# A change to a kernel

A Trainium2 kernel in raw Bass. Each change is traced through the code before it is run; then its result is given, and at the end why.

## The inputs

From the reference program:

~~~python
D_MODEL = 1024
BATCH = 1
SEQ = 512
DEPTH = 2
CHUNK = 64
Q_BLOCK = 128
HEAD_DIM = 64
N_HEADS_DIFF = 4
DIFF_V_DIM = 2 * HEAD_DIM
N_HEADS_SB = 8
N_HEADS_FOX = 8
W_DIFF = N_HEADS_DIFF * DIFF_V_DIM
W_SB = N_HEADS_SB * HEAD_DIM
W_FOX = N_HEADS_FOX * HEAD_DIM
D_MIX = W_DIFF + W_SB + W_FOX
ROT_DIM = HEAD_DIM // 4
ROPE_THETA = 500000.0
NORM_EPS = 1e-6
IN_SPLITS = [W_DIFF, W_DIFF, W_DIFF, W_DIFF,
             W_SB, W_SB, W_SB, W_SB,
             W_FOX, W_FOX, W_FOX, W_FOX,
             N_HEADS_FOX]
D_IN = sum(IN_SPLITS)
GRID_W = 64
CTX_LEN = 256
N_MIXERS = 4
EPS = 1e-6
NEG_INF = -1e30
F32 = jnp.float32
HY_ORDER = 2
HY_SHORT = 3
HY_EMB = 33
HY_FFN = 64
HY_FAST_DECAY = 0.3
HY_SLOW_DECAY = 1.5
HY_TARGET = 1e-2
HY_SHIFT = 0.05
SW_HQ = 16
SW_HKV = 4
SW_REP = SW_HQ // SW_HKV
SW_HD = 64
SW_WINDOW = 128
SW_BLOCK = SW_WINDOW
ROPE_BASE = 10000.0
GD_H = 8
GD_DK = 128
GD_DV = 128
GD_QK = GD_H * GD_DK
GD_V = GD_H * GD_DV
GD_CONV = 3
GD_CHUNK = 64
def setup_inputs(seed=0):
    out = dict(first_inputs(seed))
    for name, value in second_inputs(seed + 1).items():
        if name != "x":
            out[name + "_2"] = value
    return out
def setup_inputs(seed=0):
    import zlib
    import numpy as np
    out = dict(_drawn_inputs(seed))
    spreads = {}
    factors = {'diff_subln': 3.566,
     'ctx_2': 4.753,
     'ada_b_2': 3.944,
     'norm1_w_2': 8.0,
     'norm2_w_2': 39.707,
     'final_norm_w_2': 8.675,
     'hy_b_in_2': 7.938,
     'hy_short_b_2': 7.566,
     'hy_ffn_b1_2': 5.915,
     'hy_ffn_b2_2': 4.331,
     'hy_sin_freq_2': 8.0,
     'hy_b_out_2': 64.0,
     'sw_sink_2': 8.0}
    for name, (base, spread) in spreads.items():
        noise = np.random.default_rng([zlib.crc32(name.encode()), seed]).standard_normal(out[name].shape)
        drawn = base * np.exp(spread * noise) if base else spread * noise
        out[name] = jnp.asarray(drawn.astype(out[name].dtype))
    for name, factor in factors.items():
        out[name] = (out[name] * factor).astype(out[name].dtype)
    return out
~~~

## The kernel

This version passes the check below. Parts that the changes do not touch are left out, as marked.

~~~python
from contextlib import ExitStack
import math
import numpy as np
import concourse.bass as bass
from concourse import mybir
F32 = mybir.dt.float32
BF16 = mybir.dt.bfloat16
ALU = mybir.AluOpType
ACT = mybir.ActivationFunctionType
AX_X = mybir.AxisListType.X
P = 128
D = 1024
KD = D // P
T = 512
TC = 256
# ... lines 16 to 28 left out
    at = 0
# ... lines 30 to 53 left out
    two = lambda a: np.concatenate([a, a], axis=0)
    blk = lambda a: np.block([[a, np.zeros_like(a)], [np.zeros_like(a), a]]).astype(np.float32)
    c["rope"] = np.concatenate([two(rc), two(rs), blk(perm)], axis=1)
    row = np.repeat(np.arange(T // 64, dtype=np.float32), 64)
# ... lines 58 to 79 left out
        tt = np.linspace(0.0, 1.0, L, dtype=np.float32)[:, None]
# ... lines 81 to 96 left out
class Map:
    def __init__(self, at=0):
        self.at = at
    def take(self, n):
        a = self.at
        self.at += n
        return a
# ... lines 104 to 107 left out
        self.last = None
        self.phase = 0
        self.loop = None
    def mark(self, sem=None):
        sem = sem or f"{self.name}_step"
        self.counts[sem] = self.counts.get(sem, 0) + 1
        self.last = (self.sems[sem], self.counts[sem])
        return self.sems[sem]
# ... lines 116 to 118 left out
        self.last = None
# ... lines 120 to 131 left out
    first, last = A.sems["_range"]
# ... lines 133 to 135 left out
    return sum(1 for x in who[:t + 1] if x == who[t])
# ... lines 137 to 144 left out
def build(nc, a, out):
    with ExitStack() as ctx:
        S = {}
# ... lines 148 to 162 left out
        ID_, ON_, GV_, LV_, LS_, MOD_ = (total.take(P), total.take(P), total.take(N_GV), total.take(N_LV),
                                         total.take(DEPTH * N_LV), total.take(2 * 96))
        MISC_ = total.take(96)
        SC_ = total.take(KD * 32)
        IDB_ = total.take(64)
# ... lines 168 to 170 left out
        ps = ctx.enter_context(nc.psum_tensor("ps", [P, 8, 512], F32))
        def v(at, *dims, p=P, p0=0):
            n = int(np.prod(dims))
            x = M[p0:p0 + p, at:at + n]
            if len(dims) == 2:
                x = x.rearrange("p (a b) -> p a b", b=dims[1])
            if len(dims) == 3:
                x = x.rearrange("p (a b c) -> p a b c", b=dims[1], c=dims[2])
            return x
# ... lines 180 to 185 left out
        IDENT, ONES = v(ID_, P), v(ON_, P)
        MISC = v(MISC_, 96)
# ... lines 188 to 190 left out
        IDB = half_words(IDB_, P)
# ... lines 192 to 200 left out
        block = ctx.enter_context(nc.Block())
        eps_col = MISC[:, 0:1]
        one_col = MISC[:, 1:2]
        mm = nc.tensor.matmul
        tr = nc.tensor.transpose
        act = nc.scalar.activation
        tt, ts, stt = nc.vector.tensor_tensor, nc.vector.tensor_scalar, nc.vector.scalar_tensor_tensor
# ... lines 208 to 268 left out
        def act_norm(A, src, sq, rs, n, bank, turn):
# ... lines 270 to 272 left out
            act(rs, ps[:, bank, 0:n], ACT.Sqrt, bias=eps_col, scale=1.0 / D).then_inc(A.mark("rstd"), 1)
# ... lines 274 to 310 left out
        SMALL = MISC[:, 32:96]
# ... lines 312 to 316 left out
        def pe_hyb_proj(A, st):
            A.e.wait_ge(S["rstd"], 1)
            for j in range(len(HK)):
# ... lines 320 to 347 left out
                if j % 4 == 3:
# ... lines 349 to 351 left out
                    if c == 8:
                        A.e.wait_ge(S["m_ready"], 1)
# ... lines 354 to 367 left out
        def dve_mod_cols(A, l, c):
            A.e.wait_ge(S["k_ready"], c + 1)
            nc.vector.transpose(MTURN, ps[:, 4 + c % 2, :]).then_inc(A.mark("m_ready"), 1)
            A.e.wait_ge(*A.last)
            dst = v(MOD_, DEPTH, 96)[:, bass.ds(l, 1), 32 * c:32 * c + 32].rearrange("p o (a b) -> p (o a) b", b=2)
            tt(dst, MTURN.rearrange("p (a b) -> p a b", b=32)[:, :, 0:2],
               lv("ada_b", 16 * c, 16).unsqueeze(2).to_broadcast([P, 16, 2]), ALU.add).then_inc(A.mark(), 1)
        SQ = v(QT_, KD, 512)
        RS = v(TMP_, 512)
        def act_hyb_proj(A, l):
            e = A.e
            act(RS, ps[:, 7, :], ACT.Sqrt, bias=eps_col, scale=1.0 / D).then_inc(A.mark("rstd"), 1)
# ... lines 380 to 384 left out
            for j in range(len(HK)):
# ... lines 386 to 390 left out
                if j == 35:
                    A.e.wait_ge(S["d_ready"], 1)
                    act(SMALL[:, 2:4], ps[:, 7, 0:2], ACT.Exp).then_inc(A.mark("a_ready"), 1)
                if j == 11:
                    FT = SMALLROW
                    A.e.wait_ge(S["b_ready"], 1)
                    act(FT[1], FT[1], ACT.Exp, scale=-1.0).then_inc(A.mark(), 1)
                    A.e.wait_ge(*A.last)
                    act(FT[1], FT[1], ACT.Ln, bias=MISC[0:8, 1:2]).then_inc(A.mark("c_ready"), 1)
            A.e.wait_ge(S["const_in"], 48)
            end_phase(A)
        def dve_forget_arguments(A):
            FT = SMALLROW
            A.e.wait_ge(S["f_ready"], 1)
            ts(FT[0], ps[0:8, 7, :], lv("f_bias", p=8), None, ALU.add).then_inc(A.mark(), 1)
# ... lines 406 to 411 left out
        def dve_forget_sums(A):
# ... lines 413 to 416 left out
            tt(HOT, IDENT[:, 0:8], IDENT[:, 32:40], ALU.add).then_inc(A.mark(), 1)
            A.e.wait_ge(*A.last)
            tt(HOT, HOT, IDENT[:, 64:72], ALU.add).then_inc(A.mark(), 1)
# ... lines 420 to 476 left out
        def dve_rope(A, r):
# ... lines 478 to 483 left out
            tt(x, x, RT, ALU.add).then_inc(A.mark(), 1)
# ... lines 485 to 495 left out
        def pe_attn(A):
            for s in range(len(UN) + LAG):
                if s < len(UN):
                    kind, pair, i = UN[s]
                    if s >= 2:
                        A.e.wait_ge(S["probs"], s - 1)
# ... lines 502 to 512 left out
                    m.then_inc(A.mark("scores"), 1)
                if s >= LAG:
# ... lines 515 to 517 left out
                    if done > 0:
                        A.e.wait_ge(S["turned_out"], done)
                    A.e.wait_ge(S["weights"], u + 1)
                    lo = 512 - (i + 1) * P if kind == 1 else 0
# ... lines 522 to 525 left out
                    m.then_inc(A.mark("turned"), 1)
# ... lines 527 to 530 left out
        def pe_pv(A, hh):
            kind, pair = HEADS[hh]
            A.e.wait_ge(S["turned_out"], NQ * (hh + 1))
# ... lines 534 to 536 left out
            wide = P if kind == 0 else 64
# ... lines 538 to 542 left out
            m.then_inc(A.mark("o_full"), 1)
        def act_attn(A):
            mxn = 0
            for s in range(len(UN) + LAG):
                if s < len(UN):
# ... lines 548 to 551 left out
                    if s >= 4:
                        A.e.wait_ge(S["turned"], s - 3)
                    if kind == 1:
                        A.e.wait_ge(S["scores"], s + 1)
                        act(pset[:, :, 512 - kw:512], ps[:, b0:b0 + 2, 0:kw], ACT.Sigmoid, scale=-1.0).then_inc(A.mark("probs"), 1)
                    else:
                        mxn += 1
                        A.e.wait_ge(S["maxima"], mxn)
                        for c in range(2):
                            at = 2 * (s % 4) + c
                            act(pset[:, c, 0:kw], ps[:, b0 + c, 0:kw], ACT.Exp, bias=SMALL[:, 16 + at:17 + at],
                                accum_out=SMALL[:, 32 + at:33 + at]).then_inc(A.mark("probs" if c else None), 1)
                if s >= LAG:
# ... lines 565 to 567 left out
                    A.e.wait_ge(S["turned"], u + 1)
                    if i == 0 and hh >= 2:
                        A.e.wait_ge(S["o_full"], hh if hh == 4 else hh - 1)
# ... lines 571 to 573 left out
                    act(dst, src, ACT.Copy).then_inc(A.mark("turned_out"), 1)
            end_phase(A)
        def dve_attn(A):
            def evac_o(hh):
                kind, pair = HEADS[hh]
                A.e.wait_ge(S["o_full"], hh + 1)
                if kind == 0:
                    nc.vector.tensor_copy(QT[:, pair, :], ps[:, 6 + hh % 2, :]).then_inc(A.mark("o_out"), 1)
                else:
                    g = GT[:, 4 * kind + pair, :]
                    tt(g, ps[:, 6 + hh % 2, :], g, ALU.mult).then_inc(A.mark("o_out"), 1)
# ... lines 585 to 587 left out
            for s in range(len(UN) + LAG + 1):
                if s < len(UN):
                    kind, pair, i = UN[s]
                    kw = (i + 1) * P
                    if kind != 1:
                        at = 16 + 2 * (s % 4)
                        A.e.wait_ge(S["scores"], s + 1)
                        nc.vector.tensor_reduce(SMALL[:, at:at + 2], ps[:, 2 * (s % 2):2 * (s % 2) + 2, 0:kw], AX_X, ALU.max,
                                                negate=True).then_inc(A.mark("maxima"), 1)
                if 1 <= s <= len(UN):
# ... lines 598 to 603 left out
                    A.e.wait_ge(S["probs"], u + 1)
# ... lines 605 to 612 left out
                    else:
# ... lines 614 to 616 left out
                        if kind == 0:
# ... lines 618 to 621 left out
                            stt(p0, p0, inv[:, 0:1], p1, ALU.mult, ALU.add).then_inc(A.mark("weights"), 1)
# ... lines 623 to 674 left out
        def act_hyb_out(A):
            for h in range(4):
                act(SQS[:, h, :], QT[:, h, :], ACT.Square).then_inc(A.mark("squares"), 1)
            for h in range(4):
                A.e.wait_ge(S["stat"], h + 1)
                act(RSH[:, h, :], ps[:, h, :], ACT.Sqrt, bias=eps_col, scale=1.0 / P).then_inc(A.mark("rstd"), 1)
# ... lines 681 to 684 left out
            act(RS, ps[:, 0, :], ACT.Sqrt, bias=eps_col, scale=1.0 / D).then_inc(A.mark("rstd"), 1)
# ... lines 686 to 689 left out
        def dve_hyb_out(A):
# ... lines 691 to 699 left out
            for k in range(KD):
                stt(YS[:, k, :], YS[:, k, :], lv("g_post", k), RS, ALU.mult, ALU.mult).then_inc(A.mark(), 1)
                scaled = A.last
                if k:
                    tt(XT[:, k - 1, :], XT[:, k - 1, :], YS[:, k - 1, :], ALU.add).then_inc(A.mark("b_ready"), 1)
                A.e.wait_ge(*scaled)
            tt(XT[:, KD - 1, :], XT[:, KD - 1, :], YS[:, KD - 1, :], ALU.add).then_inc(A.mark("b_ready"), 1)
# ... lines 707 to 709 left out
        def act_mod_norm(A, n, sq, rs, layer, which, turn, bank=7):
            L, X, H = side(n)
            act_norm(A, X, sq, rs, L, bank, turn)
            for k in range(KD):
                A.e.wait_ge(S["scaled"], (turn - 1) * KD + k + 1)
                act(H[:, k, :], H[:, k, :], ACT.Identity, bias=mod(layer, which, k, n)).then_inc(A.mark("h_ready"), 1)
        def dve_mod_norm(A, n, sq, rs, layer, which, norm, turn):
            L, X, H = side(n)
# ... lines 718 to 720 left out
            stt(g, sc, 1.0, gv(norm, layer * KD, KD), ALU.add, ALU.mult).then_inc(A.mark(), 1)
# ... lines 722 to 762 left out
        def load_filter_out(e, sem, n):
            c, o = UNITS[n]
            for d in range(2):
                lo = o * 2048 + d * 1024 + c * 512
                e.dma_start(v(W3_, 512, p=64, p0=64 * d), a["hy_ffn_w3_2"][:, lo:lo + 512]).then_inc(sem, 16)
            e.dma_start(FB, a["hy_filter_bias_2"][o:o + 1, c * 512:(c + 1) * 512]).then_inc(sem, 16)
        def pe_filter(A, y, j, m, bank):
            r = 64 * (m % 2)
            lo = j * P
# ... lines 772 to 775 left out
        def dve_filter(A, y, n, j, done, bank, biased=None):
# ... lines 777 to 780 left out
            if j == 0:
                A.e.wait_ge(*A.last)
                tt(y.HE[0:1, 0, 0, :], y.HE[0:1, 0, 0, :], FB, ALU.add).then_inc(A.mark(biased), 1)
        def dve_filter_fold(A, y, j, half):
# ... lines 785 to 787 left out
            if half == 0:
                tt(x0, ra, rb, ALU.add).then_inc(A.mark(), 1)
                tt(x1, ra, rb, ALU.subtract).then_inc(A.mark(), 1)
                A.e.wait_ge(*A.last)
                tt(ra, rc, rd, ALU.add).then_inc(A.mark(), 1)
                tt(rb, rc, rd, ALU.subtract).then_inc(A.mark(), 1)
            else:
                tt(rc, x0, ra, ALU.add).then_inc(A.mark(), 1)
                tt(rd, x0, ra, ALU.subtract).then_inc(A.mark(), 1)
                A.e.wait_ge(*A.last)
                tt(ra, x1, rb, ALU.add).then_inc(A.mark(), 1)
                tt(rb, x1, rb, ALU.subtract).then_inc(A.mark("filter_folded"), 1)
        def act_hy_a(A, y):
# ... lines 801 to 812 left out
            for j in range(24):
# ... lines 814 to 818 left out
                act(y.UT[j % 2][:, 1:L + 1], ps[:, j % 4, 0:L], ACT.Identity, bias=gv("hy_b_in", j)).then_inc(A.mark("act_out"), 1)
# ... lines 820 to 824 left out
        def pe_hy_a(A, y, st):
# ... lines 826 to 830 left out
            for j in range(24):
# ... lines 832 to 846 left out
                for t in range(y.ne):
                    if j == FILTER_AT[t]:
                        if t == 0:
                            A.e.wait_ge(S["const_in"], 16 * 9)
                            A.e.wait_ge(S["i_ready"], 1)
# ... lines 852 to 865 left out
        def dve_hy_a(A, y):
            L = y.L
            dve_mod_norm(A, y.n, v(KS_, KD, L), v(y.Q_, L), 0, 0, "norm1", 1)
            for r in range(2):
# ... lines 870 to 873 left out
                ts(x, src, gv("ffn_b1" if r == 0 else "ffn_b2", p=rows), gv("freq", r, p=rows), ALU.add, ALU.mult).then_inc(A.mark(), 1)
                A.e.wait_ge(*A.last)
                ts(n, x, 1 / TWO_PI, MAGIC, ALU.mult, ALU.add).then_inc(A.mark(), 1)
                A.e.wait_ge(*A.last)
                ts(n, n, -MAGIC, None, ALU.add).then_inc(A.mark(), 1)
                A.e.wait_ge(*A.last)
                stt(x, n, -PI2_HI, x, ALU.mult, ALU.add).then_inc(A.mark(), 1)
                A.e.wait_ge(*A.last)
                stt(x, n, -PI2_LO, x, ALU.mult, ALU.add).then_inc(A.mark(), 1)
# ... lines 883 to 887 left out
            nc.vector.tensor_copy(y.HR, y.H2[:, ::-1]).then_inc(A.mark("i_ready"), 1)
# ... lines 889 to 892 left out
            for j in range(24):
                u, o = y.UT[j % 2], y.U3[:, j, :]
                A.e.wait_ge(S["act_out"], j + 1)
                ts(o, u[:, 1:L + 1], gv("hy_sw", 24 + j), gv("hy_sb", j), ALU.mult, ALU.add).then_inc(A.mark(), 1)
                A.e.wait_ge(*A.last)
                stt(o, u[:, 0:L], gv("hy_sw", j), o, ALU.mult, ALU.add).then_inc(A.mark(), 1)
                A.e.wait_ge(*A.last)
                stt(o, u[:, 2:L + 2], gv("hy_sw", 48 + j), o, ALU.mult, ALU.add).then_inc(A.mark("dve_out"), 1)
# ... lines 901 to 907 left out
        def pe_hy_b(A, y, st):
            ne = y.ne
            def spectrum(n):
# ... lines 911 to 913 left out
                if n:
                    A.e.wait_ge(S["turned_out"], 2 * ne * n)
# ... lines 916 to 931 left out
            def turn(n):
# ... lines 933 to 937 left out
                for j in range(2 * ne):
                    for b in range(4):
                        m = tr(ps[:, j, b * P:(b + 1) * P], y.FOLD[:, j // ne, b, j % ne * P:(j % ne + 1) * P], IDENT)
                    m.then_inc(A.mark("turned"), 1)
            def data(n):
                c, o = UNITS[n]
                A.e.wait_ge(S["turned_out"], 2 * ne * (n + 1))
# ... lines 945 to 956 left out
            def inverse(n):
                KS = y.KS[n % 2]
                for b in range(4):
# ... lines 960 to 975 left out
                    m.then_inc(A.mark("o_full"), 1)
# ... lines 977 to 988 left out
        def act_hy_b(A, y):
            ne = y.ne
            load_filter_out(A.e, S["filter_in"], 1)
            for n in range(-1, LAST + 1):
                if n < LAST:
                    KS = y.KS[(n + 1) % 2]
                    if n >= 1:
                        A.e.wait_ge(S["o_full"], 4 * n)
# ... lines 997 to 1005 left out
                    for j in range(2 * ne):
                        A.e.wait_ge(S["turned"], 2 * ne * (n + 1) + j + 1)
                        act(y.natural(c)[:, j, :], ps[:, j, :], ACT.Copy).then_inc(A.mark("turned_out"), 1)
                if n >= 0:
                    for b in range(4):
                        A.e.wait_ge(S["o_full"], 4 * n + b + 1)
# ... lines 1012 to 1016 left out
        def dve_hy_b(A, y):
            ne, L, H = y.ne, y.L, y.H
            def products(n):
# ... lines 1020 to 1022 left out
                for i in range(2 * ne):
# ... lines 1024 to 1033 left out
                    if i == 0:
                        tt(ki, q[2], q[3], ALU.add).then_inc(A.mark(), 1)
# ... lines 1036 to 1038 left out
                    else:
                        tt(ki, q[2], q[3], ALU.add).then_inc(A.mark("d_ready"), 1)
                    A.e.wait_ge(*A.last)
            def fold(n):
                c = UNITS[n][0]
                for b in range(4):
                    u = y.U3[:, 4 * c + b, :]
                    tt(y.FOLD[:, 0, b, :], u[:, 0:H], u[:, H:L][:, ::-1], ALU.add).then_inc(A.mark(), 1)
# ... lines 1047 to 1052 left out
            def gate(n, b):
# ... lines 1054 to 1057 left out
                tt(z[:, 0:H], pa[:, 1:H + 1], pb[:, 1:H + 1], ALU.add).then_inc(A.mark(), 1)
# ... lines 1059 to 1061 left out
            for n in range(-1, LAST + 1):
# ... lines 1063 to 1068 left out
                if n < 0:
                    A.e.wait_ge(S["turned"], 2 * ne)
# ... lines 1071 to 1091 left out
        def dve_proj_out(A, n, tmp, layer, bias):
            L, X, _ = side(n)
            for b in range(KD):
                A.e.wait_ge(S["psum_full"], b + 1)
                g = mod(layer, 2, b, n)
                if bias:
                    ts(tmp, ps[:, b, 0:L], gv(bias, b), g, ALU.add, ALU.mult).then_inc(A.mark(), 1)
                    A.e.wait_ge(*A.last)
                    tt(X[:, b, :], X[:, b, :], tmp, ALU.add).then_inc(A.mark(), 1)
                    A.e.wait_ge(*A.last)
                else:
                    stt(X[:, b, :], ps[:, b, 0:L], g, X[:, b, :], ALU.mult, ALU.add).then_inc(A.mark(), 1)
# ... lines 1104 to 1116 left out
        GROUP = 4
# ... lines 1118 to 1182 left out
        def act_moe_a(A, m_):
# ... lines 1184 to 1191 left out
            for z, n in enumerate(m_.sides):
                L, _, t0 = m_.side(n)[0:3]
                A.e.wait_ge(S["psum_full"], z + 1)
                act(LOGITS[:, t0 * P:t0 * P + L], ps[0:16, 4 + z, 0:L], ACT.Copy).then_inc(A.mark("act_out"), 1)
            for z, n in enumerate(m_.sides):
                L, _, t0 = m_.side(n)[0:3]
                A.e.wait_ge(S["maxima"], z + 1)
                for t in range(L // P):
                    act(AFF[:, t0 + t, :], ps[:, 6 - z, (t0 + t) * 16:(t0 + t + 1) * 16], ACT.Exp,
                               bias=MISC[:, 48 + t0 + t:49 + t0 + t], accum_out=MISC[:, 56 + t0 + t:57 + t0 + t]).then_inc(A.mark(), 1)
                act(MISC[:, 4:5], MISC[:, 2:3], ACT.Copy).then_inc(A.mark("probs"), 1)
            A.e.wait_ge(S["const_in"], 32)
            end_phase(A)
        def pe_moe_a(A, m_):
# ... lines 1206 to 1216 left out
            for z, n in enumerate(m_.sides):
# ... lines 1218 to 1223 left out
                m.then_inc(A.mark("scores"), 1)
            end_phase(A)
        def dve_moe_a(A, m_):
# ... lines 1227 to 1231 left out
            for z, n in enumerate(m_.sides):
                L, _, t0 = m_.side(n)[0:3]
                nt = L // P
                A.e.wait_ge(S["scores"], z + 1)
                nc.vector.tensor_reduce(MISC[:, 48 + t0:48 + t0 + nt],
                                               ps[:, 6 - z, t0 * 16:(t0 + nt) * 16].rearrange("p (t x) -> p t x", x=16),
                                               AX_X, ALU.max, negate=True).then_inc(A.mark("maxima"), 1)
                A.e.wait_ge(S["probs"], z + 1)
                inv = MISC[:, 64 + t0:64 + t0 + nt]
                nc.vector.reciprocal(inv, MISC[:, 56 + t0:56 + t0 + nt]).then_inc(A.mark(), 1)
# ... lines 1242 to 1247 left out
        def pe_moe_b(A, m_):
# ... lines 1249 to 1254 left out
            for z, n in enumerate(m_.sides):
                H = side(n)[2]
                for t in range(side(n)[0] // P):
                    for half in range(2):
                        if g >= 4:
                            A.e.wait_ge(S["turned_out"], g - 3)
                        for k in range(4):
                            m = tr(ps[:, g % 4, k * P:(k + 1) * P], H[:, half * 4 + k, t * P:(t + 1) * P], IDENT)
                        m.then_inc(A.mark("turned"), 1)
                        g += 1
            for z, n in enumerate(m_.sides):
                L, _, t0 = m_.side(n)[0:3]
                A.e.wait_ge(S["b_ready"], z + 1)
                for t in range(L // P):
                    m = tr(ps[:, 4 + z, (t0 + t) * 16:(t0 + t + 1) * 16], ROW[5][:, (t0 + t) * P:(t0 + t + 1) * P],
                           IDENT[0:16, 0:16])
                m.then_inc(A.mark("c_ready"), 1)
            end_phase(A)
        def act_moe_b(A, m_):
            for z, n in enumerate(m_.sides):
                L, _, t0 = m_.side(n)[0:3]
                A.e.wait_ge(S["a_ready"], z + 1)
                act(ROW[0][:, t0 * P:t0 * P + L], ps[0:16, 6 + z, 0:L], ACT.Copy).then_inc(A.mark("d_ready"), 1)
            g = 0
            for n in m_.sides:
                HN = m_.side(n)[3]
                for t in range(side(n)[0] // P):
                    for half in range(2):
                        A.e.wait_ge(S["turned"], g + 1)
                        act(HN[:, t, half * 512:(half + 1) * 512], ps[:, g % 4, :], ACT.Copy).then_inc(A.mark("turned_out"), 1)
                        g += 1
            end_phase(A)
        def dve_moe_b(A, m_):
            for z, n in enumerate(m_.sides):
# ... lines 1289 to 1304 left out
                nc.vector.tensor_reduce(SM(8), gt, AX_X, ALU.add).then_inc(A.mark(), 1)
                nc.vector.tensor_tensor_scan(ce, one_col[0:16].to_broadcast([16, L]), eq, 0.0, ALU.mult, ALU.add).then_inc(A.mark(), 1)
                A.e.wait_ge(*A.last)
                ts(SM(9), SM(8), -1.0, float(cap), ALU.mult, ALU.add).then_inc(A.mark(), 1)
# ... lines 1309 to 1311 left out
                tt(gt, gt, eq, ALU.add).then_inc(A.mark(), 1)
                A.e.wait_ge(*A.last)
                nc.vector.tensor_tensor_scan(ce, one_col[0:16].to_broadcast([16, L]), gt, 0.0, ALU.mult, ALU.add).then_inc(A.mark(), 1)
# ... lines 1315 to 1317 left out
                ts(sl, sl, -1.0, None, ALU.add).then_inc(A.mark("b_ready"), 1)
            for z, n in enumerate(m_.sides):
# ... lines 1320 to 1330 left out
        def pe_aux(A, m_, spot):
            for n in m_.spots.get(spot, ()):
# ... lines 1333 to 1349 left out
                elif kind == "g":
                    A.e.wait_ge(S["sel_scaled"], i // 2 + 1)
                    for t in range(4):
                        m = tr(ps[:, bank, t * P:(t + 1) * P], SEL[:, t, i * P:(i + 1) * P], IDENT)
                elif kind == "gc":
                    A.e.wait_ge(S["sel_scaled"], i + 1)
                    for t in range(2):
                        m = tr(ps[:, bank, t * P:(t + 1) * P], SELC[:, t, i * P:(i + 1) * P], IDENT)
# ... lines 1358 to 1368 left out
        def act_aux(A, m_, spot):
            for n in m_.spots.get(spot, ()):
# ... lines 1371 to 1375 left out
                if kind == "x":
                    for d in range(2):
                        ins = act(m_.XS[i % 2][:, 2 * j + d, :, 0:CAP_L],
                                  ps[:, bank, 256 * d:256 * d + 256].rearrange("p (e s) -> p e s", s=CAP_L), ACT.Copy)
                        ins.then_inc(A.mark("aux_act" if d else None), 1)
                elif kind == "xc":
                    for d in range(2):
                        ins = act(m_.XS[i % 2][:, 2 * j + d, :, CAP_L:],
                                  ps[:, bank, P * d:P * d + P].rearrange("p (e s) -> p e s", s=CAP_C), ACT.Copy)
                        ins.then_inc(A.mark("aux_act" if d else None), 1)
                elif kind == "g":
                    act(m_.G[i % 2], ps[:, bank, :], ACT.Copy).then_inc(A.mark("aux_act"), 1)
                else:
                    act(m_.GC[i % 2], ps[:, bank, 0:256], ACT.Copy).then_inc(A.mark("aux_act"), 1)
        def dve_aux(A, m_, spot):
            for n in m_.spots.get(spot, ()):
# ... lines 1392 to 1397 left out
                if kind == "y":
                    stt(XT[:, j, :], ps[:, bank, :], mod(m_.layer, 5, j, 0), XT[:, j, :], ALU.mult, ALU.add)\
                        .then_inc(A.mark("aux_dve"), 1)
                else:
                    for d in range(2):
                        k = 2 * j + d
                        stt(CT[:, k, :], ps[:, bank, 256 * d:256 * d + 256], mod(m_.layer, 5, k, 1), CT[:, k, :], ALU.mult, ALU.add)\
# ... lines 1405 to 1408 left out
        def pe_moe_d(A, m_, st):
# ... lines 1410 to 1412 left out
            for e in range(N_EXP):
# ... lines 1414 to 1473 left out
                m.then_inc(A.mark("o_full"), 1)
# ... lines 1475 to 1490 left out
        def pe_turn(A, m_, e, pair):
# ... lines 1492 to 1494 left out
            for k in range(4):
                m = tr(ps[:, 2, k * P:(k + 1) * P], m_.GU[:, k * P:(k + 1) * P], IDENT)
            m.then_inc(A.mark("turned"), 1)
# ... lines 1498 to 1508 left out
        def act_moe_d(A, m_):
            A.e.dma_start(PAIR, a["k_pair"]).then_inc(S["const_in"], 16)
            def copy(e, pair):
                A.e.wait_ge(S["psum_full"], 2 * e + pair + 1)
                if e or pair:
                    A.e.wait_ge(S["turned"], 2 * e + pair)
                act(m_.GU, ps[:, pair, :], ACT.Copy).then_inc(A.mark("act_out"), 1)
            def silu(e, pair):
                A.e.wait_ge(S["turned"], 2 * e + pair + 1)
                if e and pair == 0:
                    A.e.wait_ge(S["o_full"], e)
# ... lines 1520 to 1528 left out
            for e in range(N_EXP):
# ... lines 1530 to 1543 left out
                A.e.wait_ge(S["o_full"], e + 1)
                r = 64 * (e % 2)
                for dh in range(2):
                    act(m_.YE[e // 2 % 2][r:r + 64, dh * 512:(dh + 1) * 512], ps[64 * dh:64 * dh + 64, 7, :], ACT.Copy)\
# ... lines 1548 to 1552 left out
        def dve_moe_d(A, m_):
# ... lines 1554 to 1566 left out
            def scale(group):
                A.e.wait_ge(S["aux_full"], gathered(m_, group) + 1)
                for n in m_.sides:
                    L, cap, t0, _, SEL = m_.side(n)
                    lo = group * GROUP
                    for t in range(L // P):
                        x = SEL[:, t, lo * cap:(lo + GROUP) * cap].rearrange("p (e s) -> p e s", s=cap)
                        g = AFF[:, t0 + t, lo:lo + GROUP].unsqueeze(2).to_broadcast([P, GROUP, cap])
                        last = n == m_.sides[-1] and t == L // P - 1
                        tt(x, x, g, ALU.mult).then_inc(A.mark("sel_scaled" if last else None), 1)
            for e in range(N_EXP):
# ... lines 1578 to 1590 left out
                if m_.ctx:
                    YC = m_.YC[e // GROUP % 2]
                    r = 32 * (e % 4)
                    A.e.wait_ge(S["ctx_o_full"], e + 1)
                    dst = [YC[r:r + 32, dh * 512:(dh + 1) * 512] for dh in range(2)]
                    for dh in range(2):
                        nc.vector.tensor_copy(dst[dh], ps[64 * dh:64 * dh + 32, 5, :]).then_inc(A.mark(), 1)
                    A.e.wait_ge(*A.last)
                    for dh in range(2):
                        tt(dst[dh], ps[64 * dh + 32:64 * dh + 64, 5, :], dst[dh], ALU.add)\
                            .then_inc(A.mark("ctx_o_out" if dh else None), 1)
                dve_aux(A, m_, (e, 5, 1))
            dve_aux(A, m_, "last")
# ... lines 1604 to 1615 stand in the diff
        SQW = lambda L: v(PT_, KD, L)
        SWT = [("q", 0, t) for t in range(8)] + [("k", n, t) for n in (0, 1) for t in range(2)] + \
              [("v", 0, t) for t in range(4)] + [("v", 1, t) for t in range(2)]
        def act_sw_a(A):
            e = A.e
            for dst, src in ((v(AX_, 1024), a["k_axial"][:, 0:1024]), (APM, a["k_axial"][:, 1024:1152]),
                             (v(OS_, 512), a["k_masks"])):
                e.dma_start(dst, src).then_inc(S["const_in"], 16)
            for n in (0, 1):
                L = side(n)[0]
                if n:
                    A.e.wait_ge(S["stat"], n)
                act_mod_norm(A, n, SQW(L), v(RT2_ + 512 * n, L), 1, 0, n + 1, bank=7 - n)
            for j, (w, n, t) in enumerate(SWT):
# ... lines 1630 to 1632 left out
                for i, (dst, src, sc) in enumerate(sw_dests(j)):
                    last = i == len(sw_dests(j)) - 1
                    act(dst, src, ACT.Copy, scale=sc).then_inc(A.mark("act_out" if last else None), 1)
            A.e.wait_ge(S["const_in"], 48)
            end_phase(A)
        def sw_dests(j):
            w, n, t = SWT[j]
            L = (T, TC)[n]
            b = ps[:, j % 4, :]
            if w == "q":
                return [(QS[:, t, :], b, 0.125)]
            if w == "v":
                return [(VS[:, (2 + t) if n == 0 else t, :], b[:, 0:256], 1.0)]
            lo = TC if n == 0 else 0
            return [(K2[r:r + 64, 2 * t + s, lo:lo + L], ps[64 * s:64 * s + 64, j % 4, 0:L], 1.0)
                    for s in range(2) for r in (0, 64)]
        def pe_sw_a(A, st):
            pe_norm(A, SQW(T), T, 7, 1)
            for j, (w, n, t) in enumerate(SWT):
# ... lines 1652 to 1671 left out
                if j == 1:
                    pe_norm(A, SQW(TC), TC, 6, 2)
# ... lines 1674 to 1679 left out
        def dve_sw_a(A):
# ... lines 1681 to 1687 left out
            ts(MISC[:, 80:96], gv("sink", 0, 16), -1.0, None, ALU.mult).then_inc(A.mark(), 1)
            for j in range(len(SWT)):
                if j % 2:
                    A.e.wait_ge(S["psum_full"], j + 1)
                    for i, (dst, src, sc) in enumerate(sw_dests(j)):
# ... lines 1693 to 1697 left out
        SW_ROPE = [QS[:, t, :] for t in range(8)] + [K2[:, g, TC:TC + T] for g in range(4)]
# ... lines 1699 to 1703 left out
                A.e.wait_ge(S["g_ready"], r - 1)
            A.e.wait_ge(S["act_out" if src % 2 == 0 else "dve_out"], src // 2 + 1)
            mm(ps[:, 4 + r % 2, :], APM, SW_ROPE[r], start=True, stop=True).then_inc(A.mark("e_ready"), 1)
        def dve_sw_rope(A, r):
            x = SW_ROPE[r]
            r2 = v(RT2_ + 512 * (r % 2), 512)
            A.e.wait_ge(S["e_ready"], r + 1)
            tt(r2, ps[:, 4 + r % 2, :], AXT[:, 1, :], ALU.mult).then_inc(A.mark("g_ready"), 1)
            tt(x, x, AXT[:, 0, :], ALU.mult).then_inc(A.mark(), 1)
            A.e.wait_ge(*A.last)
            A.e.wait_ge(S["g_ready"], r + 1)
            tt(x, x, r2, ALU.add).then_inc(A.mark(), 1)
# ... lines 1716 to 1769 stand in the diff
            for j in range(5):
                for h in range(2):
                    g, i, _ = SU[4 * w + 2 * h]
                    blocks = [0, 1] + [2 + kb for kb in window(i)]
                    if j < len(blocks):
                        m = mm(ps[64 * h:64 * h + 64, 7, :], VS[:, blocks[j], g * 64:(g + 1) * 64],
                               PT[(2 * w + h) % 4][:, j, :, :], start=(j == 0), stop=(j == len(blocks) - 1))
# ... lines 1777 to 1802 stand in the diff
                A.e.wait_ge(S["o_full"], w + 1)
                for h in range(2):
                    g, i, _ = SU[4 * w + 2 * h]
                    src = ps[64 * h:64 * h + 64, 7, :].rearrange("p (a b q) -> p a b q", a=2, b=2)
                    for rp in range(2):
                        nc.vector.tensor_copy(OS[64 * rp:64 * rp + 64, 2 * g:2 * g + 2, i * P:(i + 1) * P], src[:, :, rp, :])\
                            .then_inc(A.mark("o_out" if h and rp else None), 1)
# ... lines 1810 to 1850 stand in the diff
            act_norm(A, XT, v(AR_, KD, T), v(AR_ + 4096, T), T, 7, 1)
            for k in range(0, KD, 2):
                A.e.wait_ge(S["a_ready"], k + 2)
                A.e.dma_start(out[:, k:k + 2, :], HTL[:, k:k + 2, :]).then_inc(S["stored"], 16)
            A.e.wait_ge(S["stored"], 16 * KD // 2)
        def dve_final(A):
            dve_squares(A, XT, v(AR_, KD, T))
            dve_recip(A, v(AR_ + 4096, T), 1)
            for k in range(KD):
                stt(HTL[:, k, :], XT[:, k, :], gv("final", k), v(AR_ + 4096, T), ALU.mult, ALU.mult)\
                    .then_inc(A.mark("a_ready"), 1)
        MOES = [Moe(0), Moe(1)]
        H_PHASES = 3
        @block.sync
# ... lines 1865 to 1894 left out
        @block.tensor
# ... lines 1896 to 1925 left out
        @block.scalar
# ... lines 1927 to 1952 left out
        @block.vector
# ... lines 1954 to 1977 left out
        @block.gpsimd
# ... lines 1979 to 1992 left out
def pack_vectors(inp):
# ... lines 1994 to 2010 left out
    cc = np.stack([col(inp["c_2"][0]), col(inp["c_ctx_2"])], axis=2).reshape(P, -1)
# ... lines 2012 to 2017 left out
    g = {
        "c": cc, "pick": pick,
# ... lines 2020 to 2026 left out
        "dft_l": dft(T), "dft_c": dft(TC),
# ... lines 2028 to 2038 left out
def expert_slots(gate, up, down):
# ... lines 2040 to 2042 left out
    for at, (x, y, cx, cy) in enumerate(((g, u, 0, 0), (g, u, 1, 1), (d, d, 0, 1))):
# ... lines 2044 to 2080 left out
~~~

## The check

Each version is built for the chip and then run in the instruction-level simulator with its race detector on. The run must end, and the outputs must be finite and agree with the reference within bounds. A version can fail by a data race, a semaphore race, a deadlock, NaN or inf, wrong values, a read of memory that it has not written, or a refusal by the build. The simulator fills memory that was never written with NaN and refuses most reads of bytes that still belong to an earlier tile.

## Change 1, to the kernel above

~~~diff
--- before.py
+++ after.py
@@ -1604,12 +1604,12 @@
             end_phase(A)
         wm = Map(AR_)
         QS_, K2_, VS_, PT_, PP_, OS_ = (wm.take(4096), wm.take(4 * 768), wm.take(6 * 256), wm.take(2 * 2560),
-                                        wm.take(3 * 1280), wm.take(4096))
+                                        wm.take(4 * 1280), wm.take(4096))
         AX_, AP_, MK_, RT2_ = wm.take(1024), wm.take(P), wm.take(512), wm.take(1024)
         assert wm.at <= AR_END
         QS, K2, VS = v(QS_, 8, 512), v(K2_, 4, 768), v(VS_, 6, 256)
         PT = [v(at + i * 2560, 5, 4, P) for at in (PT_, HT_) for i in range(2)]
-        PW = [v(PP_ + i * 1280, 2, 640) for i in range(3)]
+        PW = [v(PP_ + i * 1280, 1280) for i in range(4)]
         OS = v(OS_, 8, 512)
         AXT, APM = v(AX_, 2, 512), v(AP_, P)
         WMASK = half_words(MK_, 4 * P).rearrange("p (a b) -> p a b", b=P)
@@ -1716,54 +1716,69 @@
         def roped(j):
             return [j - 3] if 3 <= j <= 10 else [j - 4] if 12 <= j <= 15 else []
         SU = [(g, i, rp) for g in range(4) for i in range(NQ) for rp in range(2)]
-        SLAG = 2
+        SLAG = 3
         def window(i):
             return list(range(max(0, i - 1), min(NQ, i + 2)))
+        def wide(u):
+            return len(window(SU[u][1])) == 3
         def fifths(u):
-            return sum(1 for _g, i, _r in SU[:u] if len(window(i)) == 3)
+            return sum(1 for x in range(u) if wide(x))
+        def score_cell(s, c, block):
+            if block < 4:
+                return ps[:, 3 * (s % 2) + c, block * P:(block + 1) * P]
+            return ps[:, 3 * (s % 2) + 2, c * P:(c + 1) * P]
         def pe_sw_c(A):
             for s in range(len(SU) + SLAG):
-                if s < len(SU):
-                    g, i, rp = SU[s]
-                    if s:
-                        A.e.wait_ge(S["probs"], s)
-                    w = window(i)
-                    lo = TC + w[0] * P
-                    q = [QS[64 * c:64 * c + 64, 2 * g + rp, i * P:(i + 1) * P] for c in range(2)]
-                    k = [K2[64 * c:64 * c + 64, g, :] for c in range(2)]
-                    for c in range(2):
-                        mm(ps[:, 2 * c, 0:TC], q[c], k[c][:, 0:TC], start=True, stop=True)
-                    for c in range(2):
-                        mm(ps[:, 2 * c, TC:512], q[c], k[c][:, lo:lo + 256], start=True, stop=False)
-                    if len(w) == 3:
-                        for c in range(2):
-                            mm(ps[:, 2 * c + 1, 0:P], q[c], k[c][:, lo + 256:lo + 384], start=True, stop=False)
-                    masked = [(x, 3 if kb < i else 2) for x, kb in enumerate(w) if kb != i]
-                    for c in range(2):
-                        for x, msk in masked:
-                            bb, cc = (2 * c, TC + x * P) if x < 2 else (2 * c + 1, 0)
-                            m = mm(ps[:, bb, cc:cc + P], IDB, WMASK[:, msk, :], start=False, stop=True)
-                    m.then_inc(A.mark("scores"), 1)
-                if s >= SLAG:
-                    u = s - SLAG
-                    g, i, rp = SU[u]
-                    nk = 2 + len(window(i))
+                u = s - SLAG
+                if u >= 0:
                     if u:
-                        A.e.wait_ge(S["turned_out"], u)
+                        A.e.wait_ge(S["turned_out"], 2 * u)
                     if fifths(u):
                         A.e.wait_ge(S["i_ready"], fifths(u))
                     A.e.wait_ge(S["weights"], u + 1)
+                    pe_sw_turn(A, u, 0)
+                if s < len(SU):
+                    g, i, rp = SU[s]
+                    if s >= 2:
+                        A.e.wait_ge(S["probs"], s - 1)
+                    q = [QS[64 * c:64 * c + 64, 2 * g + rp, i * P:(i + 1) * P] for c in range(2)]
+                    k = [K2[64 * c:64 * c + 64, g, :] for c in range(2)]
+                    lo = TC + window(i)[0] * P
                     for c in range(2):
-                        for j in range(nk):
-                            o = ps[:, 4 + c, j * P:(j + 1) * P] if j < 4 else ps[:, 6, c * P:(c + 1) * P]
-                            m = tr(o, PW[u % 3][:, c, j * P:(j + 1) * P], IDENT)
-                    m.then_inc(A.mark("turned"), 1)
-                    if u % 4 == 0 and u:
-                        pe_sw_pv(A, u // 4 - 1)
+                        mm(ps[:, 3 * (s % 2) + c, 0:TC], q[c], k[c][:, 0:TC], start=True, stop=True)
+                    for c in range(2):
+                        mm(ps[:, 3 * (s % 2) + c, TC:512], q[c], k[c][:, lo:lo + 256], start=True, stop=False)
+                    if wide(s):
+                        mm(score_cell(s, 0, 4), q[0], k[0][:, lo + 256:lo + 384], start=True, stop=False)
+                        mm(score_cell(s, 0, 4), IDB, WMASK[:, 2, :], start=False, stop=True).then_inc(A.mark("j_ready"), 1)
+                if u >= 4 and u % 4 == 0:
+                    pe_sw_pv(A, u // 4 - 1)
+                if u >= 0:
+                    A.e.wait_ge(S["turned_out"], 2 * u + 1)
+                    pe_sw_turn(A, u, 1)
+                if s < len(SU):
+                    if wide(s):
+                        A.e.wait_ge(S["j_ready"], fifths(s + 1))
+                        mm(score_cell(s, 1, 4), q[1], k[1][:, lo + 256:lo + 384], start=True, stop=False)
+                        mm(score_cell(s, 1, 4), IDB, WMASK[:, 2, :], start=False, stop=True)
+                    masked = [(x, 3 if kb < i else 2) for x, kb in enumerate(window(i)) if kb != i and x < 2]
+                    for c in range(2):
+                        for x, msk in masked:
+                            m = mm(score_cell(s, c, 2 + x), IDB, WMASK[:, msk, :], start=False, stop=True)
+                    m.then_inc(A.mark("scores"), 1)
+                if u >= 0 and wide(u):
+                    A.e.wait_ge(S["turned_out"], 2 * u + 2)
+                    for c in range(2):
+                        m = tr(ps[:, 6, c * P:(c + 1) * P], PW[u % 4][:, 640 * c + 512:640 * c + 640], IDENT)
+                    m.then_inc(A.mark("m_ready"), 1)
             pe_sw_pv(A, len(SU) // 4 - 1)
             end_phase(A)
+        def pe_sw_turn(A, u, c):
+            for j in range(4):
+                m = tr(ps[:, 6, j * P:(j + 1) * P], PW[u % 4][:, 640 * c + j * P:640 * c + (j + 1) * P], IDENT)
+            m.then_inc(A.mark("turned"), 1)
         def pe_sw_pv(A, w):
-            A.e.wait_ge(S["turned_out"], 4 * (w + 1))
+            A.e.wait_ge(S["turned_out"], 8 * (w + 1))
             A.e.wait_ge(S["i_ready"], fifths(4 * (w + 1)))
             if w:
                 A.e.wait_ge(S["o_out"], w)
@@ -1777,26 +1792,29 @@
             m.then_inc(A.mark("o_full"), 1)
         def act_sw_c(A):
             for s in range(len(SU) + SLAG):
+                u = s - SLAG
+                for c in range(2):
+                    if u >= 0:
+                        g, i, rp = SU[u]
+                        A.e.wait_ge(S["turned"], 2 * u + c + 1)
+                        if u % 4 == 0 and u >= 8 and c == 0:
+                            A.e.wait_ge(S["o_full"], u // 4 - 1)
+                        act(PT[u // 2 % 4][:, 0:4, 2 * rp + c, :], ps[:, 6, :].rearrange("p (j q) -> p j q", q=P), ACT.Copy)\
+                            .then_inc(A.mark("turned_out"), 1)
                 if s < len(SU):
-                    g, i, rp = SU[s]
-                    wd = (2 + len(window(i))) * P
                     A.e.wait_ge(S["maxima"], s + 1)
-                    if s >= 3:
-                        A.e.wait_ge(S["turned"], s - 2)
+                    if s >= 4:
+                        A.e.wait_ge(S["turned"], 2 * (s - 3))
+                        if fifths(s - 3):
+                            A.e.wait_ge(S["m_ready"], fifths(s - 3))
                     at = 2 * (s % 4)
                     for c in range(2):
-                        act(PW[s % 3][:, c, 0:wd], ps[:, 2 * c:2 * c + 2, :].rearrange("p a n -> p (a n)")[:, 0:wd], ACT.Exp,
+                        act(PW[s % 4][:, 640 * c:640 * c + 512], ps[:, 3 * (s % 2) + c, :], ACT.Exp,
                             bias=MISC[:, 32 + at + c:33 + at + c], accum_out=MISC[:, 40 + at + c:41 + at + c]).then_inc(A.mark(), 1)
+                        if wide(s):
+                            act(PW[s % 4][:, 640 * c + 512:640 * c + 640], score_cell(s, c, 4), ACT.Exp,
+                                bias=MISC[:, 32 + at + c:33 + at + c], accum_out=MISC[:, 56 + at + c:57 + at + c]).then_inc(A.mark(), 1)
                     act(MISC[:, 48 + at:50 + at], MISC[:, 48 + at:50 + at], ACT.Exp).then_inc(A.mark("probs"), 1)
-                if s >= SLAG:
-                    u = s - SLAG
-                    g, i, rp = SU[u]
-                    gi = u // 2
-                    A.e.wait_ge(S["turned"], u + 1)
-                    if u % 4 == 0 and u >= 8:
-                        A.e.wait_ge(S["o_full"], u // 4 - 1)
-                    act(PT[gi % 4][:, 0:4, 2 * rp:2 * rp + 2, :].rearrange("p j c q -> p c j q"),
-                        ps[:, 4:6, :].rearrange("p c (j q) -> p c j q", q=P), ACT.Copy).then_inc(A.mark("turned_out"), 1)
             end_phase(A)
         def dve_sw_c(A):
             def evac_o(w):
@@ -1810,41 +1828,44 @@
             for s in range(len(SU) + SLAG):
                 if s < len(SU):
                     g, i, rp = SU[s]
-                    wd = (2 + len(window(i))) * P
                     at = 2 * (s % 4)
                     nm, sink = MISC[:, 32 + at:34 + at], MISC[:, 80 + 4 * g + 2 * rp:82 + 4 * g + 2 * rp]
                     A.e.wait_ge(S["scores"], s + 1)
-                    nc.vector.tensor_reduce(nm, ps[:, 0:4, :].rearrange("p (c b) n -> p c (b n)", b=2)[:, :, 0:wd], AX_X,
-                                            ALU.max, negate=True).then_inc(A.mark(), 1)
+                    nc.vector.tensor_reduce(nm, ps[:, 3 * (s % 2):3 * (s % 2) + 2, :], AX_X, ALU.max, negate=True).then_inc(A.mark(), 1)
+                    if wide(s):
+                        n5 = MISC[:, 64 + at:66 + at]
+                        nc.vector.tensor_reduce(n5, ps[:, 3 * (s % 2) + 2, 0:2 * P].rearrange("p (c n) -> p c n", c=2), AX_X, ALU.max,
+                                                negate=True).then_inc(A.mark(), 1)
+                        A.e.wait_ge(*A.last)
+                        tt(nm, nm, n5, ALU.min).then_inc(A.mark(), 1)
                     A.e.wait_ge(*A.last)
                     tt(nm, nm, sink, ALU.min).then_inc(A.mark(), 1)
                     A.e.wait_ge(*A.last)
                     tt(MISC[:, 48 + at:50 + at], nm, sink, ALU.subtract).then_inc(A.mark("maxima"), 1)
                 if 1 <= s <= len(SU):
                     u = s - 1
-                    wd = (2 + len(window(SU[u][1]))) * P
+                    wd = 640 if wide(u) else 512
                     at = 2 * (u % 4)
                     A.e.wait_ge(S["probs"], u + 1)
                     sm = MISC[:, 40 + at:42 + at]
                     tt(sm, sm, MISC[:, 48 + at:50 + at], ALU.add).then_inc(A.mark(), 1)
+                    if wide(u):
+                        A.e.wait_ge(*A.last)
+                        tt(sm, sm, MISC[:, 56 + at:58 + at], ALU.add).then_inc(A.mark(), 1)
                     A.e.wait_ge(*A.last)
                     nc.vector.reciprocal(sm, sm).then_inc(A.mark(), 1)
                     A.e.wait_ge(*A.last)
                     for c in range(2):
-                        x = PW[u % 3][:, c, 0:wd]
+                        x = PW[u % 4][:, 640 * c:640 * c + wd]
                         ts(x, x, sm[:, c:c + 1], None, ALU.mult).then_inc(A.mark("weights" if c else None), 1)
-                if s >= SLAG:
-                    u = s - SLAG
+                u = s - SLAG
+                if u >= 0 and wide(u):
                     g, i, rp = SU[u]
-                    gi = u // 2
-                    if len(window(i)) == 3:
-                        A.e.wait_ge(S["turned"], u + 1)
-                        if u >= 8:
-                            A.e.wait_ge(S["o_full"], u // 4 - 1)
-                        nc.vector.tensor_copy(PT[gi % 4][:, 4, 2 * rp:2 * rp + 2, :], ps[:, 6, 0:2 * P].rearrange("p (c q) -> p c q", q=P))\
-                            .then_inc(A.mark("i_ready"), 1)
-                if s >= 7 and (s - 7) % 4 == 0:
-                    evac_o((s - 7) // 4)
+                    A.e.wait_ge(S["m_ready"], fifths(u + 1))
+                    nc.vector.tensor_copy(PT[u // 2 % 4][:, 4, 2 * rp:2 * rp + 2, :], ps[:, 6, 0:2 * P].rearrange("p (c q) -> p c q", q=P))\
+                        .then_inc(A.mark("i_ready"), 1)
+                if u >= 5 and (u - 5) % 4 == 0:
+                    evac_o((u - 5) // 4)
             evac_o(len(SU) // 4 - 1)
             end_phase(A)
         def act_final(A):
~~~

### Trace

1. The hunks in order.
- Arena: `PP_` grows from 3\*1280 to 4\*1280 words; `PW` becomes four flat 1280-word slots; `OS_`, `AX_`, `AP_`, `MK_` and `RT2_` shift.
- `SLAG` 2→3; `wide`, `fifths` and `score_cell` are defined. Scores use banks 0-2 or 3-5 by `s % 2`.
- `pe_sw_c`: turns go to bank 6 one half at a time, the fifth blocks to bank 6 under `m_ready`, and `j_ready` is new. `turned` and `turned_out` now count 2 per unit.
- `pe_sw_pv`: waits for `8 * (w + 1)`.
- `act_sw_c`: copies come first, the PW slot is `s % 4`, and the fifth block has its own Exp with sums in MISC 56-63.
- `dve_sw_c`: a second reduce into MISC 64-71, an extra add, `i_ready` behind `m_ready`, `evac_o` at u = 5, 9, and so on.

2. Space. The arena sum is 4096+3072+1536+5120+5120+4096+1024+128+512+1024 = 25728 words, up 1280 (5 KiB). `AR_END` is in a left-out line, so `assert wm.at <= AR_END` cannot be evaluated. All moved buffers are named through their offsets, and `k_masks` still goes to `v(OS_, 512)`.

3. Names. `S["j_ready"]` needs an entry in `S`, which is filled in left-out lines. `m_ready` exists in the passing code (`dve_mod_cols`). In this phase PE alone marks `j_ready` and `m_ready`. `wide` in `pe_pv` is a local of that function and does not collide.

4. Unit pattern. NQ = 4, so there are 32 units, 8 per g; i = 0,0,1,1,2,2,3,3. Wide units have u % 8 in 2..5, and `fifths(8)` = 4. Each half of a slot has 640 words: `640*c + 512` to `640*c + 640` ends at 1280 for c = 1, inside the slot.

5. Score contents. The second's start clears the bank's bits but not the data of `[0:TC]`, and overwrites its own columns; the later mask adds (the Trainium skill on PSUM: a matmul without `first_mm` adds where the bit is set). Does anything with start touch that bank before the deferred mask? Between them come the fifth cell (bank 2 or 5), `pe_sw_pv` (bank 7) and `pe_sw_turn` (bank 6). None does.
Masks: i=0 has x=1 with mask 2; i=3 has x=0 with mask 3; wide has x=0 with mask 3 and the fifth with mask 2. This matches the old list. `masked` is never empty, so `m` is a score matmul.

6. Fifth cells share one bank. Cell 0 is written from partitions 0-63, cell 1 from 64-127: different row tiles, one bank. The PSUM page of the Trainium skill warns that such writes may collide. The cell 0 mask matmul increments `j_ready`, and PE waits `S["j_ready"], fifths(s + 1)` before cell 1. At s=2 the count is 1, at s=3 it is 2, at s=29 it is 16; each matches. Cell 1's start clears cell 0's bits, but cell 0 is complete by then and its data stays.
Does the full-height mask race the half-height matmul just before it? It uses all rows, the earlier one's included, so the two are not disjoint row tiles; MATMULs start and complete in program order by the TensorE page. How a detector treats a 64-row tile followed by a 128-row one is not stated; the old code also added the 128-row mask to 64-row scores without a wait, though with other matmuls between. A small doubt remains.

7. Score banks reused. At s=2 PE waits `probs` 1, the end of ACT's unit 0, and DVE's reduces of unit 0 precede `maxima` 1. At s=31 it waits for 30, unit 29. ACT reads only after `maxima`, so it does not meet DVE in a bank, and DVE's next reduce is in the other set.

8. Bank 6. Turn(u,0) waits `turned_out` 2u and, through `i_ready` fifths(u), the DVE copy of any earlier fifth. Turn(u,1) waits 2u+1. The fifth transposes wait 2u+2. DVE waits `m_ready` fifths(u+1), at u=2 value 1. ACT's next bank-6 read needs `turned` 2(u+1)+1, which PE issues after `i_ready`. Every pair is ordered.

9. Deadlock in a middle trip, s=11, u=8. PE: `weights` 9 comes from DVE trip 9; turn(8,0); `probs` 10 from ACT trip 9; scores part; pv(1) needs `turned_out` 16, `i_ready` 4 and `o_out` 1. `evac_o(0)` runs at DVE u=5, trip 8, needing `o_full` 1 from PE u=4. Then `turned_out` 17 comes from ACT trip 11, whose first half needs `turned` 17 (already issued) and `o_full` 1. ACT reaches trip 11 after `maxima` 11 from scores 10. PE then issues turn(8,1) and scores 11; ACT takes the second copy before its `maxima` wait. No cycle.
For wide u=10, trip 13: the end of PE's trip waits `turned_out` 22, which ACT gives before `maxima` 14. DVE then gets `m_ready` 5 and frees the next PE trip. Closed.

10. PW reuse. ACT at s=4 writes slot 0 after `turned` 2, both halves of unit 0. At s=6 it waits `turned` 6 and `m_ready` fifths(3) = 1, the fifth of unit 2, whose slot it overwrites. At s=31 it waits `turned` 56 and `m_ready` fifths(28) = 14, units up to 27. Correct, and `m_ready` 14 comes from PE trip 29 or 30 (unit 26 or 27 is u%8=2,3, so trip 30), whose requirements ACT has met by then.

11. PT reuse. ACT at u=8 writes slot 0 and waits `o_full` 1, pv(0), which read slots 0 and 1. At u=12, `o_full` 2. DVE's old `o_full` wait for block 4 is gone: is u=10 into slot 1 still ordered after pv(0)? PE issued pv(0) at u=4, before the transposes behind `m_ready` 5, and matmuls complete in order; besides, `evac_o(0)` in DVE trip 8 waited `o_full` 1. For u=18, slot 1, pv(2) was read at PE u=12, and `evac_o(2)` ran at u=13. Closed. Copy shape `[P,4,128]` into `[:, 0:4, 2*rp+c, :]` agrees on both sides.

12. PV. `turned_out` 8(w+1) is both halves of four units; at w=0 it is called at u=4, where 8 has been waited. Calls: u=4..28 give w=0..6, the last call gives w=7 with 64. `evac_o` at u=5..29 gives 0..6, then 7. `o_out` w precedes bank 7 reuse.

13. Softmax numbers. `nm` is the negated maximum, so `ALU.min` with `n5` gives the negated larger one. A wait on `A.last` follows both reduces, and each dependent DVE step has its wait. MISC columns: 32-39, 40-47, 48-55, 56-63, 64-71, sinks 80-95; disjoint. The fifth sum is written only for wide units and read only for wide ones. DVE reads unit s-4's sums in its trip s-3, before `maxima` s+1 lets ACT overwrite them. The last marked ACT instruction of a unit raises `probs`, behind the other Exps in ACT's strict FIFO. Scaling covers 640 or 512 words, exactly what ACT wrote.

14. Tail. Trips 32-34 have no scores; u=29 is the last wide unit and gets its `m_ready` 16 and `i_ready` 16. `lo` and `q` are read only under `s < len(SU)`.

15. Weighing. No printed line shows a fault. The riskiest access is cell 1 of the shared fifth bank, ordered after cell 0 by `A.e.wait_ge(S["j_ready"], fifths(s + 1))`. What stays open is `AR_END`, the existence of `j_ready`, and the treatment of the full-height mask following a half-height matmul. The forecast is a pass.

Verdict before the run: it passes the check (chance of passing: 83 in 100).

### Result

The version passed the check. It also gave the right result on a Trainium2 chip.

## Why change 1 passed

A near version failed with a data race:

~~~text
PsumBankConflict: PSUM bank conflict (core 0): PE WRITE(ps) and the earlier PE WRITE(ps) both use PSUM bank 1, partitions 0-31, and nothing orders them: the earlier instruction is PE instruction #5708 and engine PE is only synchronized with PE instructions through #5698. PSUM collision: two Tensor Engine matmuls from different row tiles (stationary operands at SBUF partitions 64 and 0, tiling mode 64x128) write the same PSUM bank quadrant (partitions 0-127 and 0-127) without ordering. The PE array runs different row tiles of one tiling mode concurrently; on trn2 this is NRT error 1004 (PSUM_COLLISION) at 4 or more fp32 columns per matmul and silently wrong sums at 1-2 columns.
[cut]
~~~

From that version to this one (the hunks that bear on the fault; 4 others are left out):

~~~diff
--- before.py
+++ after.py
@@ -1720,19 +1720,12 @@
         def window(i):
             return list(range(max(0, i - 1), min(NQ, i + 2)))
-        def width(u):
-            return (2 + len(window(SU[u][1]))) * P
+        def wide(u):
+            return len(window(SU[u][1])) == 3
         def fifths(u):
-            return sum(1 for x in range(u) if width(x) == 640)
-        def score_pieces(s, c):
-            lo = TC + window(SU[s][1])[0] * P
-            if width(s) == 512:
-                return [(512 * c, 0, 256), (512 * c + 256, lo, 256)]
-            if c == 0:
-                return [(0, 0, 256), (256, lo, 256), (512, lo + 256, P)]
-            return [(640, 0, 256), (896, lo, P), (1024, lo + P, 256)]
-        def score_cell(s, at, n):
-            return ps[:, 3 * (s % 2) + at // 512, at % 512:at % 512 + n]
-        def scores_of(s):
-            return ps[:, 3 * (s % 2):3 * (s % 2) + 3, :].rearrange("p b n -> p (b n)")[:, 0:2 * width(s)]
+            return sum(1 for x in range(u) if wide(x))
+        def score_cell(s, c, block):
+            if block < 4:
+                return ps[:, 3 * (s % 2) + c, block * P:(block + 1) * P]
+            return ps[:, 3 * (s % 2) + 2, c * P:(c + 1) * P]
         def pe_sw_c(A):
             for s in range(len(SU) + SLAG):
@@ -1749,9 +1742,14 @@
                     if s >= 2:
                         A.e.wait_ge(S["probs"], s - 1)
-                    for x in range(len(score_pieces(s, 0))):
-                        for c in range(2):
-                            at, key, n = score_pieces(s, c)[x]
-                            mm(score_cell(s, at, n), QS[64 * c:64 * c + 64, 2 * g + rp, i * P:(i + 1) * P],
-                               K2[64 * c:64 * c + 64, g, key:key + n], start=True, stop=(x == 0))
+                    q = [QS[64 * c:64 * c + 64, 2 * g + rp, i * P:(i + 1) * P] for c in range(2)]
+                    k = [K2[64 * c:64 * c + 64, g, :] for c in range(2)]
+                    lo = TC + window(i)[0] * P
+                    for c in range(2):
+                        mm(ps[:, 3 * (s % 2) + c, 0:TC], q[c], k[c][:, 0:TC], start=True, stop=True)
+                    for c in range(2):
+                        mm(ps[:, 3 * (s % 2) + c, TC:512], q[c], k[c][:, lo:lo + 256], start=True, stop=False)
+                    if wide(s):
+                        mm(score_cell(s, 0, 4), q[0], k[0][:, lo + 256:lo + 384], start=True, stop=False)
+                        mm(score_cell(s, 0, 4), IDB, WMASK[:, 2, :], start=False, stop=True).then_inc(A.mark("j_ready"), 1)
                 if u >= 4 and u % 4 == 0:
                     pe_sw_pv(A, u // 4 - 1)
@@ -1760,10 +1758,14 @@
                     pe_sw_turn(A, u, 1)
                 if s < len(SU):
-                    masked = [(x, 3 if kb < i else 2) for x, kb in enumerate(window(i)) if kb != i]
+                    if wide(s):
+                        A.e.wait_ge(S["j_ready"], fifths(s + 1))
+                        mm(score_cell(s, 1, 4), q[1], k[1][:, lo + 256:lo + 384], start=True, stop=False)
+                        mm(score_cell(s, 1, 4), IDB, WMASK[:, 2, :], start=False, stop=True)
+                    masked = [(x, 3 if kb < i else 2) for x, kb in enumerate(window(i)) if kb != i and x < 2]
                     for c in range(2):
                         for x, msk in masked:
-                            m = mm(score_cell(s, c * width(s) + TC + x * P, P), IDB, WMASK[:, msk, :], start=False, stop=True)
+                            m = mm(score_cell(s, c, 2 + x), IDB, WMASK[:, msk, :], start=False, stop=True)
                     m.then_inc(A.mark("scores"), 1)
-                if u >= 0 and width(u) == 640:
+                if u >= 0 and wide(u):
                     A.e.wait_ge(S["turned_out"], 2 * u + 2)
                     for c in range(2):
~~~

The easiest break is the fifth score block of a wide unit. Both halves write bank `3 * (s % 2) + 2`: `q[0]` starts at SBUF partition 0 and `q[1]` at 64, so they are different row tiles. The deciding rule comes from the message and from the Trainium skill's PSUM page: different row tiles must not write one bank quadrant at the same time.

The first cell's mask matmul marks `j_ready`. Before the second cell, PE executes `A.e.wait_ge(S["j_ready"], fifths(s + 1))`: 1 at s=2, 2 at s=3, 16 at s=29. The other score blocks keep half 0 in bank 0 or 3 and half 1 in bank 1 or 4.

The near version packed 640 columns per half end to end. `score_pieces` gave half 1 offsets 640 and 896, both in bank 1. It gave half 0's third piece offset 512, also in bank 1 for even s, and no wait stood between them. The message names PE writes to bank 1 with stationary operands at partitions 64 and 0, synchronised only through #5698. The pair is likely half 1's piece at 896 and half 0's piece at 512 in a wide unit with even s. This version removes that layout and orders the one bank still shared.

The trace in hindsight. The forecast was right. Step 6 decided it: it found the shared bank, the two row tiles and the wait that separates them.

The pass settles that `wm.at <= AR_END` holds and that `j_ready` exists, which steps 2 and 3 left to unprinted lines. It also settles that the checker accepts the full-height mask after the half-height matmul, the doubt left in step 6. The right result on the chip agrees with that, though it is not a proof of order.

To carry over. When score blocks from stationary operands at partitions 0 and 64 are repacked in PSUM, work out the bank of every piece of each half. Where both halves write one bank quadrant, look for a wait on the first half's completion before the second half's matmul.
